# A change to a kernel

A Trainium2 kernel in raw Bass. Each change is traced through the code before it is run; then its result is given, and at the end why.

## The inputs

From the reference program:

~~~python
D_MODEL = 1024
BATCH = 1
SEQ = 256
DEPTH = 2
DEC_BATCH = 1
DEC_SEQ = 64
PAST_LEN = 512
CHUNK = 64
N_EVEN = (DEPTH + 1) // 2
N_ODD = DEPTH // 2
EPS = 1e-6
A_HEADS = 8
A_HEAD_DIM = 64
A_W = A_HEADS * A_HEAD_DIM
IDX_HEADS = 4
IDX_DIM = 64
TOPK_MAX = 256
Q_BLOCK = 64
N_BUCKETS = 32
MAX_DISTANCE = 128
B_HEADS = 4
B_KEY_DIM = 64
B_VAL_DIM = 128
B_KW = B_HEADS * B_KEY_DIM
B_VW = B_HEADS * B_VAL_DIM
B_GATE_RANK = 16
B_GATE_TAU = 16.0
C_HEADS = 8
C_HEAD_DIM = 128
C_W = C_HEADS * C_HEAD_DIM
CONV_WIDTH = 4
CONV_CH = 3 * C_W
D_FF = 2816
EVEN_SIZES = (A_W, A_W, A_W, IDX_HEADS * IDX_DIM, IDX_DIM, IDX_HEADS, B_KW, B_KW, B_VW, B_VW, B_GATE_RANK)
EVEN_IN = 3 * A_W + IDX_HEADS * IDX_DIM + IDX_DIM + IDX_HEADS + 2 * B_KW + 2 * B_VW + B_GATE_RANK
ODD_SIZES = (CONV_CH, C_W, C_HEADS, C_HEADS)
ODD_IN = CONV_CH + C_W + 2 * C_HEADS
kernel_name = 'streaming_dsa_gla_gdn_macaron_step'
~~~

The reference program's inputs, by name, type and shape:

~~~text
x_prompt: float32 [1, 256, 1024]
x_sample: float32 [1, 64, 1024]
cache_attn_k: float32 [1, 1, 512, 8, 64]
cache_attn_v: float32 [1, 1, 512, 8, 64]
cache_idx_k: float32 [1, 1, 512, 64]
state_gla: float32 [1, 1, 4, 64, 128]
state_delta: float32 [1, 1, 8, 128, 128]
state_conv: float32 [1, 1, 3, 3072]
ffn_norm: float32 [2, 2, 1024]
ffn_w_gate: float32 [2, 2, 1024, 2816]
ffn_w_up: float32 [2, 2, 1024, 2816]
ffn_w_down: float32 [2, 2, 2816, 1024]
mix_norm: float32 [2, 1024]
ev_w_in: float32 [1, 1024, 3412]
ev_q_norm: float32 [1, 64]
ev_k_norm: float32 [1, 64]
rel_bias: float32 [32, 8]
ev_gate_w2: float32 [1, 16, 256]
ev_gate_b2: float32 [1, 256]
ev_gla_norm: float32 [1, 128]
ev_w_out: float32 [1, 1024, 1024]
od_w_in: float32 [1, 1024, 4112]
od_conv_w: float32 [1, 4, 3072]
od_a_log: float32 [1, 8]
od_dt_bias: float32 [1, 8]
od_norm: float32 [1, 128]
od_w_out: float32 [1, 1024, 1024]
~~~

## The kernel

This version passes the check below. Parts that the changes do not touch are left out, as marked.

~~~python
from contextlib import ExitStack
import concourse.bass as bass
from concourse import mybir
ALU = mybir.AluOpType
ACT = mybir.ActivationFunctionType
F32 = mybir.dt.float32
F32R = mybir.dt.float32r
AX = mybir.AxisListType.X
P = 128
D = 1024
KT = D // P
TP, TS = 256, 64
T = TP + TS
# ... lines 14 to 16 left out
NCH = T // CH
# ... lines 18 to 20 left out
EPS = 1e-6
# ... lines 22 to 25 left out
A_H, A_D, A_PAIRS = 8, 64, 4
# ... lines 27 to 31 left out
C_H, C_D, C_PAIRS = 8, 128, 4
N_BUCKETS, MAX_DIST = 32, 128
# ... lines 34 to 46 left out
N_EV = 2 * len(EV_LOADS)
OD_TILES = list(range(8, 16)) + list(range(0, 8)) + list(range(16, 32))
N_OD = len(OD_TILES)
GU_FFN = [0, 22 + 14, 22 + 14 + 22, 22 + 14 + 22 + 22 + 16]
GU_EV = 22
# ... lines 52 to 57 stand in the diff
def bucket_runs():
    def bucket(rel):
        n, half = abs(rel), N_BUCKETS // 2
        exact = half // 2
        if n >= exact:
            j = max(j for j in range(half - exact + 1) if n ** exact >= exact ** exact * (MAX_DIST // exact) ** j)
            n = min(half - 1, exact + j)
        return n + (half if rel > 0 else 0)
# ... lines 66 to 73 left out
def build(nc, I, O):
    with ExitStack() as ctx:
# ... lines 76 to 79 left out
        PS = ctx.enter_context(nc.psum_tensor("PS", [P, 8 * 512], F32))
# ... lines 81 to 93 left out
        xT, _ = place("xT", KT, T)
# ... lines 95 to 102 left out
        rs, _ = place("rs", 1280)
# ... lines 104 to 110 left out
        def bank(b, n=512, at=0):
            return PS[:, b * 512 + at:b * 512 + at + n]
        def banks(b, m, n):
            return PS[:, b * 512:(b + m) * 512].rearrange("p (a c) -> p a c", a=m)[:, :, 0:n]
        def view(t, at, *dims):
            n = 1
            for d in dims:
                n *= d
            flat = t[:, at:at + n]
            if len(dims) == 1:
                return flat
            names = "abcd"[:len(dims)]
            return flat.rearrange(f"p ({' '.join(names)}) -> p {' '.join(names)}",
                                  **{n_: d for n_, d in zip(names, dims)})
        act = view(RA, 0, FT, T)
        squares = view(RA, 0, KT, T)
# ... lines 127 to 142 left out
        square = view(RB, n, T); n += T
# ... lines 144 to 193 left out
        Dm = view(RB, n, NCH, C_PAIRS, P); n += 2560
# ... lines 195 to 200 left out
        colG = view(RB, n, 2, NCH, C_PAIRS); n += 40
        egc = view(RB, n, NCH, C_PAIRS); n += 20
        ncol = view(RB, n, NCH, C_PAIRS); n += 20
        bhalf = view(RB, n, NCH, C_PAIRS); n += 20
        klc = view(RB, n, NCH, C_PAIRS); n += 20
# ... lines 206 to 209 left out
        cv = view(RB, n, 3, C_PAIRS, NCH, P); n += 24 * T
# ... lines 211 to 213 left out
        uT = view(RB, n, NCH, C_PAIRS, P); n += 2560
        At = view(RB, n, NCH, C_PAIRS, P); n += 2560
        Kl = view(RB, n, NCH, C_PAIRS, P); n += 2560
        lm_at = n
        Lm = view(RB, n, NCH, C_PAIRS, P); n += 2560
        Vb = Lm
        assert n <= high_at, n
        tT = view(RA, 0, NCH, C_PAIRS, P)
        yT = view(RA, 2560, NCH, C_PAIRS, P)
        vnew = view(RA, 5120, C_PAIRS, 2, P)
        Rr = view(RA, 6144, C_PAIRS, P)
# ... lines 225 to 236 left out
        tanh_g = view(rs, 0, 2, T)
        gated = view(rs, 640, 2, T)
# ... lines 239 to 263 left out
        sq_done, total_ready, norm_sum, norm_recip, norm_rstd, h_ready = (sem(s) for s in (
            "sq_done", "total_ready", "norm_sum", "norm_recip", "norm_rstd", "h_ready"))
        consts = sem("consts")
        params_in, x_in, caches_in, small_in, out_sem = (sem(s) for s in (
            "params_in", "x_in", "caches_in", "small_in", "out_sem"))
# ... lines 269 to 314 left out
                if DN_FFN[f] <= n < DN_FFN[f] + KT:
                    return lo_done, halves_before(f, FT + n - DN_FFN[f] + 1)
            return dn_done, n + 1
        X_FFN = [0, 16, 24, 40]
        X_EV, X_OD = 8, 32
# ... lines 320 to 326 stand in the diff
        s = {k: sem("ev_" + k) for k in names.split()}
        names = ("evac ab_in ab_pe conv th silu zero_v masks g1 g2 g_rows col_pe cols_ready row_pe "
                 "row_used dexp sq sum recip rstd kq_ready kk_pe kk_used kt_evac vt_pe "
                 "vt_evac t1 u1_pe u1_evac bm y_pe y_evac t_pe u_pe t_upd u_upd cs_pe cs_evac eg qe ks_pe r_ready "
                 "vn_pe vn_evac o_pe s_pe s_upd osq osum orecip orstd osp zt og states ds_in gexp spread")
# ... lines 332 to 334 left out
        def _(sp):
            def load_gu(n):
                if n >= 2:
                    sp.wait_ge(*gu_free(n - 2))
                for dst, src in gu_source(n):
                    sp.dma_start(dst, src).then_inc(gu_loaded[n % 2], 16)
            def load_dn(n):
                if n >= 2:
                    sp.wait_ge(*dn_free(n - 2))
                dst, src = dn_source(n)
                sp.dma_start(dst, src).then_inc(dn_loaded[n % 2], 16)
            def ffn(f, following):
                wg, wu = ffn_w(I["ffn_w_gate"], f), ffn_w(I["ffn_w_up"], f)
                with sp.Fori(1, FT // 2) as i:
                    for slot in range(2):
                        sp.wait_ge(lo_done, halves_before(f, slot - 1) + 4 * i)
                        for j, w in enumerate((wg, wu)):
                            dst = gu[:, slot, j * 1024:(j + 1) * 1024].rearrange("p (k c) -> p k c", k=KT)
                            sp.dma_start(dst, w[:, :, bass.ds(256 * i + P * slot, P)]).then_inc(gu_loaded[slot], 16)
# ... lines 354 to 359 left out
                with sp.Fori(1, KT // 2) as i:
                    for slot in range(2):
                        sp.wait_ge(lo_done, halves_before(f, FT + slot - 1) + 4 * i)
                        sp.dma_start(dn[:, slot, :].rearrange("p (k c) -> p k c", k=FT),
                                     wd[:, :, bass.ds(256 * i + P * slot, P)]).then_inc(dn_loaded[slot], 16)
# ... lines 365 to 370 stand in the diff
            sp.dma_start(ipn, I["cache_idx_k"][0, 0].rearrange("(t p) d -> p t d", p=P)).then_inc(caches_in, 16)
            sp.dma_start(Sg5,
                         I["state_gla"][0, 0].rearrange("(a b) d e -> a (b d) e", b=2).rearrange("a q e -> q a e")).then_inc(caches_in, 16)
            sp.dma_start(w2[0:B_RANK, :], I["ev_gate_w2"][0]).then_inc(caches_in, 16)
            ffn(0, GU_EV)
# ... lines 376 to 379 left out
            sp.wait_ge(gu_done, GU_EV + len(EV_LOADS))
# ... lines 381 to 385 left out
            sp.wait_ge(x_upd, X_FFN[1] + 2)
            sp.wait_ge(out_sem, 16 * 8)
            sp.dma_start(Sd[:, 1, :, :], I["state_delta"][0, 0].rearrange("h d e -> d h e")).then_inc(o["ds_in"], 16)
            ffn(2, GU_OD)
            sp.wait_ge(x_upd, X_OD + 2)
            for at, c0, width in ((0, 4 * D, 16), (16, 4 * D, 16), (32, 4 * D + C_H, C_H)):
                sp.dma_start(wab[:, :, at:at + width],
# ... lines 393 to 397 left out
            sp.wait_ge(gu_done, GU_OD + 16)
# ... lines 399 to 404 left out
        def _(pe):
            mm, tr = pe.matmul, pe.transpose
            def prologue():
                pe.wait_ge(consts, 1)
                pe.wait_ge(x_in, 32)
                for i in range(3):
                    rows = P if i < 2 else TS
                    for half in range(2):
                        for k in range(4):
                            ins = tr(bank(2 * i + half)[:, k * P:k * P + rows],
                                     xnat[0:rows, i, (4 * half + k) * P:(4 * half + k + 1) * P], ident[0:rows, 0:rows])
                        ins.then_inc(pro_pe, 1)
                pe.wait_ge(params_in, 16 * 11)
                tr(bank(6)[:, 0:54], rs[0:54, 0:P], ident[0:54, 0:54])
                tr(bank(6)[:, 54:150], rs[0:96, P:2 * P], ident[0:96, 0:96])
                tr(bank(6)[:, 150:222], rs[0:72, 2 * P:3 * P], ident[0:72, 0:72]).then_inc(pro_pe, 1)
            def norm(r):
                if r == 0:
                    pe.wait_ge(pro_evac, 7)
                    for k in range(KT):
                        if k % 2 == 0:
                            pe.wait_ge(sq_done, k // 2 + 1)
                        ins = mm(bank(6, T), ones[:, :], squares[:, k, :], start=(k == 0), stop=(k == KT - 1))
# ... lines 428 to 495 left out
            def even():
# ... lines 497 to 507 left out
                for l in range(len(EV_LOADS)):
# ... lines 509 to 514 left out
                        combine_x()
                    if l == 6:
                        raw_scores_y()
                    if l == 7:
                        combine_y()
# ... lines 520 to 527 stand in the diff
                attention()
                pe.wait_ge(s["ob_ready"], 4)
                pe.wait_ge(s["pv_evac"], 5)
                project_out(DN_EV, X_EV)
            def key_token_rows():
# ... lines 533 to 549 left out
            def combine_x():
                pe.wait_ge(s["raw_used"], 1)
                pe.wait_ge(s["dwi_ready"], 1)
# ... lines 553 to 561 left out
            def combine_y():
                pe.wait_ge(s["raw_used"], 2)
                pe.wait_ge(s["comb_used"], 1)
                weigh(4, bank(7)[CH:P, :], lambda p: rYS[:, p, 0:512])
                weigh(4, bank(4)[CH:P, 0:64], lambda p: rYS[:, p, 512:NK_S])
                weigh(1, bank(4)[0:CH, 128:256], lambda p: rY1[:, p, :], s["comb"])
            def head_sums(squared, free, n_free, done):
                pe.wait_ge(free, n_free)
                for p in range(4):
                    pe.wait_ge(squared, p + 1)
# ... lines 572 to 578 stand in the diff
            def token_rows():
                pe.wait_ge(s["ev_evac"], N_EV)
                pe.wait_ge(s["k_ready"], 4)
                pe.wait_ge(s["gate_used"], 1)
                for name, first, src, done in (("v", 0, T_V, s["vtr"]), ("k", 4, T_K, s["ktr"])):
# ... lines 584 to 589 left out
            def gla():
                pe.wait_ge(s["q_ready"], 8)
# ... lines 592 to 687 left out
                scores(4)
                turn(4)
                values(4)
            def odd():
                for l in range(16):
# ... lines 693 to 712 stand in the diff
                value_rows((4,))
                recurrence()
                pe.wait_ge(o["og"], NCH)
                project_out(DN_OD, X_OD)
            def gates():
# ... lines 718 to 730 left out
            def gate_rows(half):
                if half == 0:
                    pe.wait_ge(o["cols_ready"], 1)
                else:
                    pe.wait_ge(o["row_used"], 1)
                    pe.wait_ge(o["eg"], 1)
                for h in range(4):
                    ins = mm(bank(4 + h, T), ident[0:C_H, 4 * half + h:4 * half + h + 1].to_broadcast([C_H, P]),
                             growv(2)[0:C_H, :], start=True, stop=True)
# ... lines 740 to 747 stand in the diff
                             start=True, stop=True)
# ... lines 749 to 755 stand in the diff
                             ident[:, :], start=True, stop=True)
                ins.then_inc(o["spread"], 1)
            def kview(p, c):
                return cv[:, 1, p, c, :]
            def qview(p, c):
                return cv[:, 0, p, c, :]
            def key_products():
                pe.wait_ge(o["kq_ready"], 4)
                for c in range(NCH):
# ... lines 765 to 767 left out
                    for p in range(C_PAIRS):
# ... lines 769 to 772 left out
            def first_inverse():
                for c in range(NCH):
                    pe.wait_ge(o["t1"], c + 1)
                    if c == 0:
                        pe.wait_ge(o["kt_evac"], NCH)
                    else:
                        pe.wait_ge(o["u1_evac"], c)
                    for p in range(C_PAIRS):
                        ins = tr(bank(7)[:, p * P:(p + 1) * P], tT[:, c, p, :], ident[:, :])
                    ins.then_inc(o["u1_pe"], 1)
            def double_inverse(level):
                def y(c):
# ... lines 785 to 790 left out
                    for p in range(C_PAIRS):
                        ins = mm(bank(4 + m % 2)[:, p * P:(p + 1) * P], Dm[:, c, p, :], uT[:, c, p, :], start=True, stop=True)
                    ins.then_inc(o["y_pe"], 1)
                def tu(c):
# ... lines 795 to 798 left out
                    if level < 4:
                        if m:
                            pe.wait_ge(o["t_upd"], m)
                        for p in range(C_PAIRS):
# ... lines 803 to 806 left out
                    for p in range(C_PAIRS):
                        ins = mm(bank(7)[:, p * P:(p + 1) * P], tT[:, c, p, :], yT[:, c, p, :], start=True, stop=True)
                    ins.then_inc(o["u_pe"], 1)
                if level == 0:
                    pe.wait_ge(o["u1_evac"], NCH)
# ... lines 812 to 817 left out
            def value_rows(chunks):
                for c in chunks:
# ... lines 820 to 824 left out
                    for p in range(C_PAIRS):
                        ins = tr(bank(c % 4)[:, p * P:(p + 1) * P], cv[:, 2, p, c, :], ident[:, :])
                    ins.then_inc(o["vt_pe"], 1)
            def out_sums(n_):
                pe.wait_ge(o["osq"], n_ + 1)
                for p in range(C_PAIRS):
# ... lines 831 to 833 left out
            def out_rstd(n_):
# ... lines 835 to 837 left out
                for p in range(C_PAIRS):
# ... lines 839 to 841 left out
            def recurrence():
                pe.wait_ge(o["u_upd"], 5 * NCH)
                pe.wait_ge(o["vt_evac"], NCH)
                pe.wait_ge(o["qe"], C_PAIRS)
# ... lines 846 to 848 left out
                for n_, c in enumerate(CHUNK_ORDER):
# ... lines 850 to 854 left out
                    for p in range(C_PAIRS):
# ... lines 856 to 863 left out
                    for p in range(C_PAIRS):
                        ins = mm(bank(1)[:, p * P:(p + 1) * P], uT[:, c, p, :], Rr[:, p, :], start=True, stop=True)
# ... lines 866 to 869 left out
                    for p in range(C_PAIRS):
# ... lines 871 to 877 left out
                    for p in range(C_PAIRS):
# ... lines 879 to 895 left out
            def epilogue():
                pe.wait_ge(x_upd, X_FFN[3] + 2 + KT)
                for i in range(3):
                    rows = P if i < 2 else TS
                    for half in range(2):
                        for k in range(4):
                            ins = tr(bank(2 * i + half)[0:rows, k * P:(k + 1) * P],
                                     xT[:, 4 * half + k, i * P:i * P + rows], ident[:, :])
# ... lines 904 to 914 left out
        def _(sc):
            act_ = sc.activation
            steps = [0]
            def link(ins):
                steps[0] += 1
                ins.then_inc(act_step, 1)
                sc.wait_ge(act_step, steps[0])
            def copy(out, in_, scale=1.0):
                return act_(out, in_, ACT.Copy, scale=scale)
            def prologue():
# ... lines 925 to 930 left out
                for r0, r1, at, src in rows:
                    sc.dma_start(rs[r0:r1, at:at + P], src).then_inc(params_in, 16)
                for row, name in ((C_QN, "ev_q_norm"), (C_KN, "ev_k_norm")):
                    for par in range(2):
                        sc.dma_start(rs[row:row + 1, par * A_D:(par + 1) * A_D], I[name]).then_inc(params_in, 16)
# ... lines 936 to 939 left out
                for i in range(3):
                    n_ = P if i < 2 else TS
                    for half in range(2):
                        sc.wait_ge(pro_pe, 2 * i + half + 1)
                        copy(xT[:, 4 * half:4 * half + 4, i * P:i * P + n_],
                             bank(2 * i + half).rearrange("p (k c) -> p k c", k=4)[:, :, 0:n_]).then_inc(pro_evac, 1)
                sc.wait_ge(pro_pe, 7)
                copy(cols[:, 0:222], bank(6, 222)).then_inc(pro_evac, 1)
            def root(r):
                sc.wait_ge(norm_recip, r + 1)
                act_(rstd, rstd, ACT.Sqrt).then_inc(norm_rstd, 1)
            def split_gate_up(f, slot, c, i):
# ... lines 952 to 965 left out
                for j in range(2):
                    copy(w_parts[:, slot, 0, j * 1024:(j + 1) * 1024], gu[:, slot, j * 1024:(j + 1) * 1024])\
                        .then_inc(hi_done, 1)
            def split_down(f, slot, m, i):
# ... lines 970 to 975 left out
                for j in range(2):
                    w = slice(j * FT * P // 2, (j + 1) * FT * P // 2)
                    copy(w_parts[:, slot, 0, w], dn[:, slot, w]).then_inc(hi_done, 1)
            def split_mix(n, t):
# ... lines 980 to 984 left out
                for half in range(2):
                    if t >= 2 and half == 0:
# ... lines 987 to 989 left out
                    copy(w_mix[:, j, 0, half * 512:(half + 1) * 512].rearrange("p (k c) -> p k c", k=4),
                         raw[:, 4 * half:4 * half + 4, :]).then_inc(mix_hi, 1)
            def h_high(r, h32):
                for k in range(KT):
                    sc.wait_ge(h_made, KT * (r // 3) + k + 1)
                    copy(h_hi[:, k, :], h32[:, k, :]).then_inc(h_hi_done, 1)
            def ffn(f, gain, x_base):
                def tanh(slot, c, i):
                    sc.wait_ge(scaled, FT * f + 1 + c + 2 * i)
# ... lines 999 to 1009 stand in the diff
                with sc.Fori(0, FT // 2 - 1) as i:
                    split_gate_up(f, 0, 2, i)
                    tanh(1, 1, i)
                    split_gate_up(f, 1, 3, i)
# ... lines 1014 to 1022 left out
            def even():
                split_mix(GU_EV, 0)
                split_mix(GU_EV, 1)
                for p in range(A_PAIRS):
                    sc.wait_ge(s["kct_pe"], p + 1)
                    copy(kcT[:, p, :], bank(p)).then_inc(s["kct_evac"], 1)
                sc.wait_ge(s["kct_pe"], 5)
                copy(kiT[0:IDX_D, TP:TP + PAST], bank(7)[0:IDX_D, :])
                copy(kiT[IDX_D:P, TP:TP + PAST], bank(7)[0:IDX_D, :]).then_inc(s["kct_evac"], 1)
                root(NORM_EV)
                h_high(NORM_EV, h32_even)
                for l, tiles in enumerate(EV_LOADS):
                    for j, done in ((0, gu_half), (1, gu_done)):
# ... lines 1036 to 1039 left out
                        if T_VB <= t < T_VB + 4:
                            dst = vbx[:, (t - T_VB) // 2, :, (t % 2) * CH:(t % 2 + 1) * CH]
                            copy(dst, bank(t % 4, T).rearrange("p (c t) -> p c t", t=CH)).then_inc(s["ev_evac"], 1)
                        else:
                            copy(pr[0:w, t, :], bank(t % 4, T)[0:w, :]).then_inc(s["ev_evac"], 1)
# ... lines 1045 to 1049 left out
                    if l == 5:
                        for p in range(4):
                            sc.wait_ge(s["ev_evac"], T_Q + p + 1)
                            act_(sqE[:, p, :], pr[:, T_Q + p, :], ACT.Square).then_inc(s["qsq"], 1)
# ... lines 1054 to 1059 left out
                    if l == 9:
                        sc.wait_ge(s["qsum"], 1)
                        for p in range(4):
                            act_(sqE[:, p, :], pr[:, T_K + p, :], ACT.Square).then_inc(s["ksq"], 1)
                        sc.wait_ge(s["qk_recip"], 1)
                        act_(rs[:, 0:4 * T], rs[:, 0:4 * T], ACT.Sqrt).then_inc(s["qk_rstd"], 1)
                    if l == 11:
                        sc.wait_ge(s["qk_recip"], 2)
                        act_(rs[:, 0:4 * T], rs[:, 0:4 * T], ACT.Sqrt).then_inc(s["qk_rstd"], 1)
                sc.wait_ge(s["g_neg"], 1)
                link(act_(gx2, gx2, ACT.Exp))
                act_(gx2, gx2, ACT.Ln, bias=1.0).then_inc(s["g_ln"], 1)
                for name, dst, first in (("v", vtok, 0), ("k", ktok, 4)):
                    for i in range(3):
                        n_ = P if i < 2 else TS
                        sc.wait_ge(s[name + "tr"], i + 1)
                        copy(dst[0:n_, i, :], bank(first + i)[0:n_, :]).then_inc(s[name + "tok_evac"], 1)
# ... lines 1077 to 1084 left out
                copy(vp, PS[:, 0:1280].rearrange("p (u e) -> p u e", e=P)).then_inc(s["vp_evac"], 1)
                sc.wait_ge(s["kl_pe"], 1)
                copy(kl_bd, PS[:, 1536:2816].rearrange("p (a c e) -> p a c e", a=2, e=P)).then_inc(s["kl_evac"], 1)
                sc.wait_ge(s["go_pe"], 1)
                for p in range(B_PAIRS):
                    copy(oT[:, 4 + 2 * p:6 + 2 * p, :].rearrange("p a (c t) -> p c a t", t=CH),
# ... lines 1091 to 1093 left out
                act_(sqE, oT[:, 4:8, :], ACT.Square).then_inc(s["gsq"], 1)
# ... lines 1095 to 1097 left out
                act_(rs[:, 0:4 * T], rs[:, 0:4 * T], ACT.Sqrt).then_inc(s["grstd"], 1)
# ... lines 1099 to 1104 left out
                def turned(b):
# ... lines 1106 to 1109 left out
                    for kt, bk in enumerate([[4], [5], [4, 5], [4, 5], [5, 6, 7, 0, 1]][b]):
                        w = min(P, nk - kt * P)
                        ins = copy(pT[0:w, pt_slot(b) + kt, :], bank(bk)[0:w, :])
# ... lines 1113 to 1124 left out
            def odd():
                def tile_out(t):
# ... lines 1127 to 1130 left out
                    if t < 24:
                        if t >= 4:
                            sc.wait_ge(o["conv"], t - 3)
                        copy(qp[:, t % 4, 3:259], bank(t % 4, TP))
                        copy(qp[:, t % 4, 262:326], bank(t % 4)[:, TP:T]).then_inc(o["evac"], 1)
                    else:
                        copy(zT[:, t - 24, :], bank(t % 4, T)).then_inc(o["evac"], 1)
# ... lines 1138 to 1142 left out
                def square(g):
                    sc.wait_ge(o["silu"], 4 * g + 4)
                    if g:
                        sc.wait_ge(o["sum"], g)
                    act_(sq4, group(g), ACT.Square).then_inc(o["sq"], 1)
                def root(g):
                    sc.wait_ge(o["recip"], g + 1)
                    act_(hcol[:, g, :], hcol[:, g, :], ACT.Sqrt).then_inc(o["rstd"], 1)
# ... lines 1151 to 1155 left out
                    link(act_(growv(1)[0:C_H, :], growv(1)[0:C_H, :], ACT.Exp))
                    act_(growv(1)[0:C_H, :], growv(1)[0:C_H, :], ACT.Ln, bias=1.0).then_inc(o["g2"], 1)
                for t in range(N_OD):
                    tile_out(t)
                    if t == 1:
# ... lines 1161 to 1204 stand in the diff
                        sc.wait_ge(o["y_pe"], m + 1)
                        if level:
                            sc.wait_ge(o["u_pe"], m - NCH + 1)
                        copy(yT[:, c, :, :], bank(4 + m % 2).rearrange("p (a c) -> p a c", a=4)).then_inc(o["y_evac"], 1)
                sc.wait_ge(o["bm"], 25)
                for c in range(NCH):
                    sc.wait_ge(o["vt_pe"], c + 1)
                    for p in range(C_PAIRS):
                        ins = copy(Vb[:, c, p, :], bank(c % 4)[:, p * P:(p + 1) * P], bhalf[:, c, p:p + 1])
# ... lines 1214 to 1219 left out
                for n_, c in enumerate(CHUNK_ORDER):
# ... lines 1221 to 1223 left out
                    for par in range(2):
                        h = slice(par * CH, (par + 1) * CH)
                        ins = copy(vnew[h, :, par, :], bank(1)[h, :].rearrange("p (a e) -> p a e", a=4))
# ... lines 1227 to 1231 left out
                    copy(oT[:, :, c * CH:(c + 1) * CH], bank(2).rearrange("p (h t) -> p h t", t=CH))
                    act_(sqO, bank(2), ACT.Square).then_inc(o["osq"], 1)
                root_out(NCH - 1)
                sc.wait_ge(o["cs_pe"], 1)
                copy(csr[0:6, 0:2048], PS[0:6, 0:2048])
                copy(csr[0:6, 2048:3072], PS[0:6, 3072:4096]).then_inc(o["cs_evac"], 1)
            def epilogue():
                for i in range(3):
                    n_ = P if i < 2 else TS
                    for half in range(2):
                        sc.wait_ge(pro_pe, 7 + 2 * i + half + 1)
                        copy(ytok[0:n_, i, half * 512:(half + 1) * 512], bank(2 * i + half)[0:n_, :])\
# ... lines 1244 to 1253 left out
            root(NORM_OD)
# ... lines 1255 to 1260 left out
        def _(ve):
            tt, ts, stt, cp = ve.tensor_tensor, ve.tensor_scalar, ve.scalar_tensor_tensor, ve.tensor_copy
            steps = [0]
            def link(ins):
                steps[0] += 1
                ins.then_inc(dve_step, 1)
                ve.wait_ge(dve_step, steps[0])
            def mean_square_recip(r):
                ve.wait_ge(norm_sum, r + 1)
                link(ts(rstd, bank(6, T), 1.0 / D, EPS, ALU.mult, ALU.add))
                ve.reciprocal(rstd, rstd).then_inc(norm_recip, 1)
                ve.wait_ge(norm_rstd, r + 1)
            def norm(r, gain, h32, h_lo_):
                mean_square_recip(r)
                for k in range(KT + 1):
                    if k < KT:
                        stt(h32[:, k, :], xT[:, k, :], cols[:, gain + k:gain + k + 1], rstd, ALU.mult, ALU.mult)\
# ... lines 1278 to 1282 left out
            def split(f, raw, slot, c, i):
                for j in range(2):
                    half = raw[:, slot, j * raw.shape[2] // 2:(j + 1) * raw.shape[2] // 2]
                    w = slice(j * raw.shape[2] // 2, (j + 1) * raw.shape[2] // 2)
                    ve.wait_ge(hi_done, halves_before(f, c) + 1 + j + 4 * i)
                    tt(w_parts[:, slot, 1, w], half, w_parts[:, slot, 0, w].bitcast(F32), ALU.subtract).then_inc(lo_done, 1)
            def ffn(f, gain):
                act_hi_32 = act_hi[:, :].bitcast(F32)
                mids = (2 * FT + KT) * f
                def activate(slot, c, i):
# ... lines 1293 to 1297 left out
                    stt(gated[:, slot, :], tanh_g[:, slot, :], 1.0, gated[:, slot, :], ALU.add, ALU.mult)\
# ... lines 1299 to 1307 left out
                def residual(slot, m, i):
# ... lines 1309 to 1312 left out
                    stt(xm, tanh_g[:, slot, :], 0.25, xm, ALU.mult, ALU.add).then_inc(x_upd, 1)
                xf = xT[:, :, :].rearrange("p k t -> p (k t)")
                for k in range(KT):
                    ve.wait_ge(h_hi_done, KT * NORM_FFN[f] + k + 1)
                    stt(h_lo[:, k, :], xT[:, k, :], cols[:, gain + k:gain + k + 1], h_hi[:, k, :].bitcast(F32),
# ... lines 1318 to 1338 left out
            def residual(base_dn):
                for m in range(KT):
                    ve.wait_ge((dn_half, dn_done)[m % 2], half_count(base_dn, m))
                    tt(xT[:, m, :], bank(4 + m % 2, T), xT[:, m, :], ALU.add).then_inc(x_upd, 1)
# ... lines 1343 to 1346 left out
            def even():
# ... lines 1348 to 1370 left out
                tt(dwi, istk.unsqueeze(1).to_broadcast([P, 10, CH]),
                   wcol.rearrange("p c a -> p (c a)").unsqueeze(2).to_broadcast([P, 10, CH]), ALU.mult)\
                    .then_inc(s["dwi_ready"], 1)
# ... lines 1374 to 1377 left out
                def penalty(pen, work):
                    ts(pen[0:CH, :], work, TAKEN, -BIG, ALU.not_equal, ALU.mult)
                    return ts(pen[CH:P, :], work, TAKEN, -BIG, ALU.not_equal, ALU.mult)
# ... lines 1381 to 1384 left out
                cp(workX[0:CH, 0:192], bank(7)[0:CH, 0:192]).then_inc(s["comb_used"], 1)
                ve.wait_ge(s["comb_used"], 1)
# ... lines 1387 to 1390 left out
                cp(workY[CH:P, 0:512], bank(7)[CH:P, :])
                cp(workY[CH:P, 512:NK_S], bank(4)[CH:P, 0:64])
                cp(workY[0:CH, 0:128], bank(4)[0:CH, 128:256]).then_inc(s["comb_used"], 1)
                ve.wait_ge(s["comb_used"], 2)
                take8(workY, TOP_P // 8)
# ... lines 1396 to 1402 stand in the diff
                take8(workY, left // 2)
                ve.wait_ge(s["qk_rstd"], 1)
                ve.wait_ge(s["zero"], 2)
                for p in range(A_PAIRS):
                    for par in range(2):
                        h = slice(par * A_D, (par + 1) * A_D)
                        ins = stt(qbd[h, :, p, par * CH:(par + 1) * CH],
                                  pr[h, T_Q + p, :].rearrange("p (c t) -> p c t", t=CH), cols[h, C_QN:C_QN + 1],
                                  rs[h, p * T:(p + 1) * T].rearrange("p (c t) -> p c t", t=CH), ALU.mult, ALU.mult)
                        ins.then_inc(s["q_ready"], 1)
                ve.wait_ge(s["q_ready"], 8)
                head_rstd(s["ksum"], 2)
                take8(workY, left - left // 2)
                link(penalty(penS, workY[CH:P, :]))
                ve.wait_ge(s["qk_rstd"], 2)
                for p in range(A_PAIRS):
                    stt(pr[:, T_K + p, :], pr[:, T_K + p, :], cols[:, C_KN:C_KN + 1], rs[:, p * T:(p + 1) * T],
                        ALU.mult, ALU.mult).then_inc(s["k_ready"], 1)
                ve.wait_ge(s["gate_pe"], 1)
                for j in range(2):
                    ins = ts(gx[:, j, :], bank(4 + j, T), cols[:, C_B2 + j:C_B2 + j + 1], None, ALU.add)
                ins.then_inc(s["gate_used"], 1)
                ve.wait_ge(s["gate_used"], 1)
                stt(gx2, gx, -1.0, gx, ALU.mult, ALU.min).then_inc(s["g_neg"], 1)
                ve.wait_ge(s["g_ln"], 1)
                link(stt(gx, gx, 0.0, gx2, ALU.min, ALU.subtract))
                for p in range(B_PAIRS):
                    for c in range(NCH):
                        w = slice(c * CH, (c + 1) * CH)
                        ins = ve.tensor_tensor_scan(gB[:, p, w], ones[:, 0:CH], gx[:, p, w], 0.0, ALU.mult, ALU.add)
# ... lines 1433 to 1460 left out
                for c in (4, 0, 1, 2, 3):
                    src, dst = (5, 6) if c == 4 else (c, c + 1)
                    for p in range(B_PAIRS):
                        u = p * NCH + c
                        ins = stt(Sg(dst)[:, p, :], Sg(src)[:, p, :], es[:, p, c:c + 1], PS[:, u * P:(u + 1) * P],
                                  ALU.mult, ALU.add)
# ... lines 1467 to 1470 left out
                link(ts(view(rs, 0, 4, T), banks(0, 4, T), 1.0 / B_V, EPS, ALU.mult, ALU.add))
                ve.reciprocal(rs[:, 0:4 * T], rs[:, 0:4 * T]).then_inc(s["grecip"], 1)
# ... lines 1473 to 1475 left out
                stt(th, th, 1.0, pr[:, T_RB:T_RB + 4, :].rearrange("p a b -> p (a b)"), ALU.add, ALU.mult)
                link(stt(oT[:, 4:8, :], oT[:, 4:8, :], cols[:, C_GLA:C_GLA + 1], view(rs, 0, 4, T), ALU.mult, ALU.mult))
# ... lines 1478 to 1480 left out
                def logits(b):
# ... lines 1482 to 1488 left out
                    if b < 4:
# ... lines 1490 to 1492 left out
                        ins = stt(L, src, A_D ** -0.5, biasT[:, :, k0:NK_S], ALU.mult, ALU.add)
                    else:
                        nk = NK_S
                        stt(L[:, :, 0:512], PS[:, 0:2048].rearrange("p (a c) -> p a c", a=4), A_D ** -0.5,
                            biasT[:, :, 0:512], ALU.mult, ALU.add)
                        ins = stt(L[:, :, 512:NK_S], bank(4, 256).rearrange("p (a c) -> p a c", a=4), A_D ** -0.5,
                                  biasT[:, :, 512:NK_S], ALU.mult, ALU.add)
                    ins.then_inc(s["l_done"], 1)
                    ve.wait_ge(s["l_done"], b + 1)
                    if b:
                        pen = (None, pen1, pen2, pen3, penS)[b]
                        link(tt(L, L, pen.unsqueeze(1).to_broadcast([P, A_PAIRS, nk]), ALU.add))
                    link(ve.tensor_reduce(mx[:, b, 0, :], L, AX, ALU.max))
                    ts(mx[:, b, 1, :], mx[:, b, 0, :], -1.0, None, ALU.mult).then_inc(s["nmx"], 1)
# ... lines 1507 to 1512 left out
                def heads_out(b):
                    ve.wait_ge(s["pv_pe"], b + 1)
                    for par in range(2):
                        h = slice(par * A_D, (par + 1) * A_D)
# ... lines 1517 to 1538 left out
            def odd():
# ... lines 1540 to 1543 left out
                ts(g[3], bank(4, T)[32:32 + C_H, :], -80.0, -1.0, ALU.max, ALU.mult)
                link(ts(g[0], bank(4, T)[0:C_H, :], cols[0:C_H, 223:224], None, ALU.add))
                stt(g[1], g[0], -1.0, g[0], ALU.mult, ALU.min).then_inc(o["g1"], 1)
                ve.wait_ge(o["g2"], 1)
                link(ts(g[3], g[3], 1.0, None, ALU.add))
                ve.reciprocal(g[3], g[3])
                link(stt(g[0], g[0], 0.0, g[1], ALU.max, ALU.add))
                link(ts(g[0], g[0], cols[0:C_H, 224:225], -1.0, ALU.mult, ALU.mult))
                for c in range(NCH):
                    w = slice(c * CH, (c + 1) * CH)
                    ins = ve.tensor_tensor_scan(g[2][:, w], ones[0:C_H, 0:CH], g[0][:, w], 0.0, ALU.mult, ALU.add)
                ins.then_inc(o["g_rows"], 1)
                def conv(t):
# ... lines 1557 to 1563 left out
                    link(ts(c_, buf[:, 0:323], cols[:, C_CONV + tile_:C_CONV + tile_ + 1], None, ALU.mult))
                    for j in range(1, 4):
                        at = C_CONV + 24 * j + tile_
                        ins = stt(c_, buf[:, j:j + 323], cols[:, at:at + 1], c_, ALU.mult, ALU.add)
# ... lines 1568 to 1570 left out
                def silu(t):
# ... lines 1572 to 1574 left out
                    for c0, c1, at in ((0, 4, 0), (4, 5, TP + 3)):
                        ins = stt(dst[:, c0:c1, :], th2[:, t % 2, at:at + CH * (c1 - c0)].rearrange("p (c t) -> p c t", t=CH),
                                  1.0, cring[:, t % 4, at:at + CH * (c1 - c0)].rearrange("p (c t) -> p c t", t=CH),
                                  ALU.add, ALU.mult)
                    ins.then_inc(o["silu"], 1)
                def columns():
                    ve.wait_ge(o["col_pe"], 1)
                    for par in range(2):
                        ins = cp(colG[par * CH:(par + 1) * CH, :, :, :].rearrange("p w c a -> p (w c) a"),
                                 bank(6, 80)[0:CH, :].rearrange("p (u h) -> p u h", h=8)[:, :, par:8:2])
                    ins.then_inc(o["cols_ready"], 1)
                    ve.wait_ge(o["cols_ready"], 1)
                    ts(bhalf, colG[:, 1, :, :], 0.5, None, ALU.mult)
                def differences(half):
                    ve.wait_ge(o["row_pe"], half + 1)
                    if half == 0:
                        ve.wait_ge(o["masks"], 1)
                    cp(gl[:, 4 * half:4 * half + 4, :],
                       banks(4, 4, T).rearrange("p h (c t) -> p h c t", t=CH)[:, :, :, CH - 1])
                    for pp in range(2):
                        p = 2 * half + pp
                        for c in range(NCH):
                            row = banks(4 + 2 * pp, 2, T)[:, :, c * CH:(c + 1) * CH]
                            for dst, mask in ((At, maskI), (Dm, maskS)):
                                ins = stt(dst[:, c, p, :].rearrange("p (a t) -> p a t", a=2), row, colG[:, 0, c, p:p + 1],
                                          mask.rearrange("p (a t) -> p a t", a=2), ALU.subtract, ALU.add)
                    if half == 1:
# ... lines 1602 to 1606 left out
                    ins.then_inc(o["row_used"], 1)
                def head_rstd(g_):
                    ve.wait_ge(o["sum"], g_ + 1)
                    link(ts(hcol[:, g_, :], bank(7)[:, 10 * g_:10 * g_ + 10], 0.25, EPS, ALU.mult, ALU.add))
                    ve.reciprocal(hcol[:, g_, :], hcol[:, g_, :]).then_inc(o["recip"], 1)
                def unit_heads(g_):
                    ve.wait_ge(o["spread"], g_ + 1)
                    scale = 0.5 if g_ < 2 else 0.5 * C_D ** -0.5
                    c_ = group(g_)
                    stt(c_, c_, scale, PS[:, 2048:2048 + 4 * T], ALU.mult, ALU.mult).then_inc(o["kq_ready"], 1)
                    ve.wait_ge(o["kq_ready"], g_ + 1)
                for t in range(24):
# ... lines 1619 to 1646 stand in the diff
                for c in range(NCH):
                    ve.wait_ge(o["kk_pe"], c + 1)
                    for p in range(C_PAIRS):
                        ins = stt(Lm[:, c, p, :], bank(4)[:, p * P:(p + 1) * P], colG[:, 1, c, p:p + 1], Dm[:, c, p, :],
                                  ALU.mult, ALU.mult)
# ... lines 1652 to 1654 left out
                ve.wait_ge(o["eg"], 2)
                for p in range(C_PAIRS):
                    c_ = cv[:, 0, p, :, :].rearrange("p c (a t) -> p c a t", a=2)
                    tt(c_, c_, expG[:, 2 * p:2 * p + 2, :].rearrange("p a (c t) -> p c a t", t=CH), ALU.mult)\
                        .then_inc(o["qe"], 1)
                for c in range(NCH):
                    ve.wait_ge(o["kk_used"], 2 * NCH)
                    link(tt(tT[:, c, :, :], Lm[:, c, :, :], lev[:, 0:1, :].to_broadcast([P, C_PAIRS, P]), ALU.mult))
                    tt(tT[:, c, :, :], ident[:, :].unsqueeze(1).to_broadcast([P, C_PAIRS, P]), tT[:, c, :, :],
                       ALU.subtract).then_inc(o["t1"], 1)
                for level in range(5):
                    for c in range(NCH):
                        m = level * NCH + c
                        ve.wait_ge(o["u_pe"], m + 1)
                        if level == 0:
                            ve.wait_ge(o["t1"], NCH)
                            ve.wait_ge(o["u1_evac"], NCH)
# ... lines 1672 to 1675 left out
                        tt(uT[:, c, :, :], uT[:, c, :, :], bank(7).rearrange("p (a c) -> p a c", a=4), ALU.subtract)\
                            .then_inc(o["u_upd"], 1)
                def out_norm(n_):
                    ve.wait_ge(o["osum"], n_ + 1)
                    link(ts(ocol[:, n_, :], bank(7)[:, 4 * n_:4 * n_ + 4], 1.0 / C_D, EPS, ALU.mult, ALU.add))
# ... lines 1681 to 1688 left out
                for n_, c in enumerate(CHUNK_ORDER):
# ... lines 1690 to 1693 left out
                    for p in range(C_PAIRS):
                        ins = stt(Rr[:, p, :], bank(0)[:, p * P:(p + 1) * P], ncol[:, c, p:p + 1], Vb[:, c, p, :],
                                  ALU.mult, ALU.add)
# ... lines 1697 to 1702 left out
                    for h in range(C_H):
                        ins = stt(state_after(c)[:, h, :], state_before(c)[:, h, :], es8[:, h, c:c + 1],
                                  bank(3 + h // 4)[:, (h % 4) * P:(h % 4 + 1) * P], ALU.mult, ALU.add)
                    ins.then_inc(o["s_upd"], 1)
                    if n_ == 0:
                        ve.wait_ge(o["zt"], 1)
                        link(stt(zth, zth, 1.0, zT, ALU.add, ALU.mult))
# ... lines 1710 to 1727 left out
        def _(po):
            steps = [0]
            def link(ins):
                steps[0] += 1
                ins.then_inc(pool_step, 1)
                po.wait_ge(pool_step, steps[0])
# ... lines 1734 to 1763 left out
            def squares_of(r, x_base):
                for k in range(KT):
                    po.wait_ge(x_upd, x_base - KT + k + 3)
                    if k:
                        link(po.tensor_tensor(square, xT[:, k, :], xT[:, k, :], ALU.mult))
                        ins = po.tensor_tensor(total, total, square, ALU.add)
                    else:
                        ins = po.tensor_tensor(total, xT[:, k, :], xT[:, k, :], ALU.mult)
# ... lines 1772 to 1774 left out
            def split_mix(n, t):
                j = t % 2
                raw = gu[:, n % 2, :].rearrange("p (k c) -> p k c", k=KT)[:, :, j * P:(j + 1) * P]
                for half in range(2):
                    w = slice(half * 512, (half + 1) * 512)
                    po.wait_ge(mix_hi, mix_halves(n) + 2 * j + half + 1)
                    po.tensor_tensor(w_mix[:, j, 1, w].rearrange("p (k c) -> p k c", k=4),
                                     raw[:, 4 * half:4 * half + 4, :],
# ... lines 1783 to 1837 left out
            for level in range(5):
                for c in range(NCH):
# ... lines 1840 to 1844 left out
                    po.tensor_tensor(Dm[:, c, :, :], Lm[:, c, :, :],
                                     lev[:, level + 1:level + 2, :].to_broadcast([P, C_PAIRS, P]), ALU.mult)\
# ... lines 1847 to 1879 left out
~~~

## The check

Each version is built for the chip and then run in the instruction-level simulator with its race detector on. The run must end, and the outputs must be finite and agree with the reference within bounds. A version can fail by a data race, a semaphore race, a deadlock, NaN or inf, wrong values, a read of memory that it has not written, or a refusal by the build. The simulator fills memory that was never written with NaN and refuses most reads of bytes that still belong to an earlier tile.

## Change 1, to the kernel above

~~~diff
--- before.py
+++ after.py
@@ -52,6 +52,7 @@
 GU_OD = 80
 DN_FFN = [0, 12, 20, 32]
 DN_EV, DN_OD = 8, 28
+SUMS_AFTER, RSTD_AFTER = (6, 7, 9, 10), (8, 9, 11, 12)
 CHUNK_ORDER = (0, 4, 1, 2, 3)
 N_GU = 118
 N_DN = 40
@@ -320,7 +321,7 @@
         NORM_FFN = [0, 2, 3, 5]
         NORM_EV, NORM_OD = 1, 4
         names = ("ev_evac kct_pe kct_evac kw_pe kw_evac idx_prep raw raw_used comb "
-                 "comb_used dwi_ready qsq ksq qsum ksum qk_recip qk_rstd q_ready k_ready gate_pe gate_used g_neg "
+                 "comb_used qk_read dwi_ready qsq ksq qsum ksum qk_recip qk_rstd q_ready k_ready gate_pe gate_used g_neg "
                  "g_ln g_args g_exps bds_ready zero ktr ktok_evac vtr vtok_evac ga_pe abd_ready vp_pe vp_evac "
                  "kl_pe kl_evac su_pe sg_ready go_pe go_evac gsq gsum grecip grstd sil_t ob_ready qk_pe l_done nmx "
                  "exps_done p_ready pt_pe pt_evac pv_pe pv_evac bias_out bias_in")
@@ -365,6 +366,7 @@
             sp.dma_start(xnat[:, 0:2, :], I["x_prompt"][0].rearrange("(i p) d -> p i d", p=P)).then_inc(x_in, 16)
             sp.dma_start(xnat[0:TS, 2, :], I["x_sample"][0]).then_inc(x_in, 16)
             load_gu(0)
+            sp.wait_ge(params_in, 16 * 11)
             load_gu(1)
             sp.dma_start(kcn, I["cache_attn_k"][0, 0].rearrange("(t p) h d -> p t (h d)", p=P)).then_inc(caches_in, 16)
             sp.dma_start(vcache, I["cache_attn_v"][0, 0].rearrange("(t p) h d -> p t (h d)", p=P)).then_inc(caches_in, 16)
@@ -520,8 +522,8 @@
                     if l == 8:
                         head_sums(s["qsq"], s["comb_used"], 2, s["qsum"])
                     if l == 9:
-                        head_sums(s["ksq"], s["qk_recip"], 1, s["ksum"])
-                    if l == 10:
+                        head_sums(s["ksq"], s["qk_read"], 1, s["ksum"])
+                    if l == 12:
                         gate()
                 token_rows()
                 gla()
@@ -572,7 +574,7 @@
                     ins = mm(bank(4 + p, T), halves[:, :], sqE[:, p, :], start=True, stop=True)
                 ins.then_inc(done, 1)
             def gate():
-                pe.wait_ge(s["qk_recip"], 2)
+                pe.wait_ge(s["qk_read"], 2)
                 for j in range(2):
                     ins = mm(bank(4 + j, T), w2[0:B_RANK, j * P:(j + 1) * P], pr[0:B_RANK, T_AB, :], start=True, stop=True)
                 ins.then_inc(s["gate_pe"], 1)
@@ -693,20 +695,19 @@
                     project_in(GU_OD + l, 2 * l, h_lo_odd, o["evac"])
                     if l == 0:
                         gates()
-                    if l == 1:
+                    if l == 2:
                         gate_columns()
-                    if l == 2:
+                    if l == 3:
                         gate_rows(0)
-                    if l == 3:
+                    if l == 5:
                         gate_rows(1)
-                    if l in (5, 6, 8, 9):
-                        key_sums((5, 6, 8, 9).index(l))
-                    if l in (7, 8, 10, 11):
-                        key_rstd((7, 8, 10, 11).index(l))
-                    if l == 12:
+                    if l in SUMS_AFTER:
+                        key_sums(SUMS_AFTER.index(l))
+                    if l in RSTD_AFTER:
+                        key_rstd(RSTD_AFTER.index(l))
+                    if l == 13:
                         key_products()
-                    if l == 14:
-                        first_inverse()
+                first_inverse()
                 value_rows(range(4))
                 for level in range(5):
                     double_inverse(level)
@@ -740,8 +741,7 @@
                 ins.then_inc(o["row_pe"], 1)
             def key_sums(g):
                 if g == 0:
-                    pe.wait_ge(o["row_used"], 2)
-                    pe.wait_ge(o["eg"], 2)
+                    pe.wait_ge(o["cols_ready"], 1)
                 pe.wait_ge(o["sq"], g + 1)
                 for u in range(10):
                     ins = mm(bank(7)[:, 10 * g + u:10 * g + u + 1], sq4[:, u * P:(u + 1) * P], ones[:, 0:1],
@@ -749,7 +749,10 @@
                 ins.then_inc(o["sum"], 1)
             def key_rstd(g):
                 pe.wait_ge(o["rstd"], g + 1)
-                if g:
+                if g == 0:
+                    pe.wait_ge(o["row_used"], 2)
+                    pe.wait_ge(o["eg"], 2)
+                else:
                     pe.wait_ge(o["kq_ready"], g)
                 for u in range(10):
                     ins = mm(PS[:, 2048 + u * P:2048 + (u + 1) * P], hcol[:, g, u:u + 1].to_broadcast([P, P]),
@@ -999,11 +1002,12 @@
                     act_(tanh_g[:, slot, :], gated[:, slot, :], ACT.Tanh, scale=0.5).then_inc(tanh_done, 1)
                 if f == 0:
                     sc.wait_ge(pro_evac, 7)
-                    for j in range(4):
-                        act_(squares[:, 2 * j:2 * j + 2, :], xT[:, 2 * j:2 * j + 2, :], ACT.Square).then_inc(sq_done, 1)
                 sc.wait_ge(x_upd, x_base + 2)
                 for k in range(KT):
                     copy(h_hi[:, k, :], xT[:, k, :], cols[:, gain + k:gain + k + 1]).then_inc(h_hi_done, 1)
+                if f == 0:
+                    for j in range(4):
+                        act_(squares[:, 2 * j:2 * j + 2, :], xT[:, 2 * j:2 * j + 2, :], ACT.Square).then_inc(sq_done, 1)
                 split_gate_up(f, 1, 1, 0)
                 root(NORM_FFN[f])
                 tanh(0, 0, 0)
@@ -1161,44 +1165,33 @@
                         gates()
                     if t and t <= 24:
                         silu_tanh(t - 1)
-                    if t == 3:
+                    if t == 6:
                         sc.wait_ge(o["cols_ready"], 1)
                         act_(egc, colG[:, 0, :, :], ACT.Exp).then_inc(o["gexp"], 1)
-                    if t in (6, 8):
-                        half = t // 2 - 3
+                    if t in (8, 12):
+                        half = t // 4 - 2
                         sc.wait_ge(o["row_pe"], half + 1)
                         act_(expG[:, 4 * half:4 * half + 4, :], banks(4, 4, T), ACT.Exp).then_inc(o["eg"], 1)
-                    if t == 9:
+                    if t == 14:
                         sc.wait_ge(o["row_used"], 2)
                         act_(es8, gl, ACT.Exp)
                         act_(klc, klc, ACT.Exp)
                         act_(Dm, Dm, ACT.Exp, scale=-1.0)
                         act_(At, At, ACT.Exp).then_inc(o["dexp"], 1)
-                    if t == 11:
-                        square(0)
-                    if t == 13:
-                        root(0)
-                        square(1)
-                    if t == 15:
-                        root(1)
-                    if t == 17:
-                        square(2)
-                    if t == 19:
-                        root(2)
-                        square(3)
-                    if t == 21:
-                        root(3)
-                    if t == 25:
+                    if t in (9, 14, 16, 20):
+                        square((9, 14, 16, 20).index(t))
+                    if t in (15, 17, 21, 23):
+                        root((15, 17, 21, 23).index(t))
+                    if t == 28:
                         for c in range(NCH):
                             sc.wait_ge(o["kk_pe"], c + 1)
                             for p in range(C_PAIRS):
                                 ins = copy(Kl[:, c, p, :], bank(6)[:, p * P:(p + 1) * P], klc[:, c, p:p + 1])
                             ins.then_inc(o["kt_evac"], 1)
-                    if t == 29:
-                        sc.wait_ge(o["qe"], C_PAIRS)
-                        for c in range(NCH):
-                            sc.wait_ge(o["u1_pe"], c + 1)
-                            copy(uT[:, c, :, :], bank(7).rearrange("p (a c) -> p a c", a=4)).then_inc(o["u1_evac"], 1)
+                sc.wait_ge(o["qe"], C_PAIRS)
+                for c in range(NCH):
+                    sc.wait_ge(o["u1_pe"], c + 1)
+                    copy(uT[:, c, :, :], bank(7).rearrange("p (a c) -> p a c", a=4)).then_inc(o["u1_evac"], 1)
                 for level in range(5):
                     for c in range(NCH):
                         m = level * NCH + c
@@ -1396,7 +1389,8 @@
                 penalty(pen1, workY[0:CH, 0:128])
                 def head_rstd(summed, n_):
                     ve.wait_ge(summed, 1)
-                    link(ts(view(rs, 0, 4, T), banks(4, 4, T), 1.0 / A_D, EPS, ALU.mult, ALU.add))
+                    ts(view(rs, 0, 4, T), banks(4, 4, T), 1.0 / A_D, EPS, ALU.mult, ALU.add).then_inc(s["qk_read"], 1)
+                    ve.wait_ge(s["qk_read"], n_)
                     ve.reciprocal(rs[:, 0:4 * T], rs[:, 0:4 * T]).then_inc(s["qk_recip"], 1)
                 left = TOP_S // 8 - TOP_P // 8
                 head_rstd(s["qsum"], 1)
@@ -1619,28 +1613,18 @@
                     conv(t)
                     if t:
                         silu(t - 1)
-                    if t == 2:
+                    if t == 5:
                         columns()
-                    if t == 4:
+                    if t == 8:
                         differences(0)
-                    if t == 6:
+                    if t == 12:
                         differences(1)
-                    if t == 12:
-                        head_rstd(0)
-                    if t == 14:
-                        head_rstd(1)
-                    if t == 16:
-                        unit_heads(0)
-                    if t == 18:
-                        unit_heads(1)
-                        head_rstd(2)
-                    if t == 20:
-                        head_rstd(3)
-                    if t == 22:
-                        unit_heads(2)
-                    if t == 23:
-                        unit_heads(3)
+                    if t in (14, 16, 20, 22):
+                        head_rstd((14, 16, 20, 22).index(t))
+                    if t in (18, 20, 23):
+                        unit_heads((18, 20, 23).index(t))
                 silu(23)
+                unit_heads(3)
                 ve.wait_ge(o["gexp"], 1)
                 stt(ncol, egc, -1.0, colG[:, 1, :, :], ALU.mult, ALU.mult)
                 ve.wait_ge(o["dexp"], 1)
~~~

### Trace

1. Hunks in order.
- Constants: `SUMS_AFTER = (6, 7, 9, 10)`, `RSTD_AFTER = (8, 9, 11, 12)`.
- New semaphore `qk_read`.
- SP: `wait_ge(params_in, 16 * 11)` before `load_gu(1)`.
- PE even: key head sums wait on `qk_read` 1; `gate()` moves from l 10 to 12 and waits on `qk_read` 2 (banks 4 to 7).
- PE odd: columns l 1→2, rows l 2→3 and 3→5, sums and rstd moved, products l 12→13, `first_inverse()` after the loop.
- `key_sums`: `row_used` 2 and `eg` 2 replaced by `cols_ready` 1. `key_rstd(0)` takes those two waits.
- ACT FFN 0: the squares come after the `h_hi` copies.
- ACT odd: exps at t 6, 8, 12, 14; squares at 9, 14, 16, 20; roots at 15, 17, 21, 23; `Kl` copies at 28; `uT` copies after the loop.
- DVE even: `ts` increments `qk_read`, then waits.
- DVE odd: columns t=5, differences 8 and 12, rstd 14, 16, 20, 22, unit heads 18, 20, 23 and after the loop.

2. SP wait. ACT issues the parameter loads, and PE's prologue already waits for the same 176. Can SP block them? `load_gu(0)` and both x loads are issued earlier, and the printed ACT issues wait on nothing later from SP. ACT lines 925 to 930 and 936 to 939 are left out. No cycle is visible.

3. `qk_read`. The first `head_rstd` reads banks 4 to 7 in `ts(view(rs...), banks(4, 4, T)...)` and increments to 1 on completion. PE's ksum matmuls wait for 1, so the bank read is finished. The reciprocal is in place in `rs` and no longer touches PSUM. `ve.wait_ge(s["qk_read"], n_)` with n_=1, then 2, replaces the link before the reciprocal. The second `ts` writes `rs` only after `q_ready` 8, so the q readers are finished. `gate()` overwrites banks 4 and 5 after `qk_read` 2, which is after the last ksum read. DVE performs that read before it waits on `gate_pe`, so the chain has no cycle.

4. FFN 0 squares. Does PE need them before ACT can reach them? PE's norm waits on `sq_done` 1 to 4. ACT first waits `pro_evac` 7 and `x_upd`, then copies `h_hi`. Neither printed wait depends on the norm's sum, and `root(NORM_FFN[f])` still follows the squares. The writes to `squares` remain after `pro_evac` 7. This closes as far as printed lines go.

5. Odd schedule, early part. PE pass l produces tiles 2l and 2l+1. Columns: PE after l=2 (tiles to 5), DVE at t=5, ACT `egc` at t=6 after `cols_ready`. Rows 0: PE after l=3 waits `cols_ready` 1; ACT and DVE read at t=8, whose tile comes from l=4, and PE is free to run l=4. Rows 1: PE after l=5 waits `row_used` 1 and `eg` 1, both available at t=8. These trips advance.

6. Bank 7 around `key_sums(0)`. `gate_rows(1)` writes `bank(4 + h, T)` for h=0..3, so h=3 fills bank 7, columns 0 to 319, and raises `row_pe` to 2. Two readers follow. ACT at t=12 runs `act_(expG[:, 4:8...], banks(4, 4, T), ACT.Exp)`, which includes bank 7, and raises `eg` to 2. DVE at t=12 runs `differences(1)`: `cp(gl..., banks(4, 4, T)...)`, then for pp=1 `banks(6, 2, T)`, again with bank 7, ending in `row_used` 2.
After l=6 PE runs `key_sums(0)`, whose u=0..9 matmuls write `bank(7)[:, 0:10]`. These columns lie inside chunk c=0 of the row that both readers want.

7. Does any wait of `key_sums(0)` cover those readers? `cols_ready` 1 dates from DVE t=5. `sq` 1 comes from ACT `square(0)` at t=9, before ACT reaches t=12. It waits only for `silu` 4, which DVE completes in `silu(3)` at t=4. So both can be met while t=12 is still ahead on both engines. Could PE's pass l=6 supply the order? The body of `project_in` is left out, but tile 12 is produced by that pass, and ACT's t=12 body begins with `tile_out(12)`, which needs it. Thus the t=12 exp cannot be a condition of tile 12 in l=6 without a cycle. The later `eg` 2 and `row_used` 2 waits stand in `key_rstd(0)`, after l=8, too late for sums 0 and also for `key_sums(1)` after l=7. Nothing orders PE's writes to bank 7 with ACT's or DVE's reads. The Trainium skill's PSUM page says that a TensorE write and an ACT or DVE access in one bank and quadrant need a semaphore between them, even at disjoint columns. Here the columns are the same, and a late reader would also take sums of squares for gate values.

8. Is the old order recovered by data? `head_rstd(0)` at DVE t=14 reads the sums after its own t=12 work, but it does not delay PE's write. The conflict stands.

9. Later trips. Square 1 at t=14 needs `sum` 1 from l=6; root 0 at t=15 needs `recip` 1 from DVE t=14; `key_rstd(0)` after l=8 needs `rstd` 1. Unit 0 at t=18 has its tile from l=9 before `key_rstd(1)` waits `kq_ready` 1. Sums 3 after l=10 need `sq` 4 from t=20, whose tile is in l=10. `key_rstd(2)` after l=11 needs `kq_ready` 2 from t=20, and `key_rstd(3)` after l=12 needs `kq_ready` 3 from t=23. These advance. `unit_heads(3)` after DVE's loop gives `kq_ready` 4 to the products.

10. `key_products()` after l=13: tiles up to 27 exist. ACT copies bank 6 into `Kl` at t=28, after `tile_out(28)`, whose tile belongs to l=14. Does PE need `kt_evac` inside the products? Each of five chunks uses the same bank 6, since ACT reads `bank(6)` for every c, so reuse needs such a wait. Lines 765 to 767, where it would stand, are left out. If it is there, PE waits for ACT at c=1 while ACT waits for tile 28: a hang. Before the change, t=25 matched l=12. This is a strong second suspicion, but it lies later in execution.

11. Weighing. The bank 7 conflict rests on printed lines: the waits moved out of `key_sums` leave the write after l=6 unordered with the t=12 reads. It is met around l=6, well before the likely hang at l=13. The race detector is expected to report the bank 7 access first; a deadlock is the main alternative.

Verdict before the run: it fails with a data race (chance of passing: 3 in 100).

### Result

The version failed with a data race.

~~~text
PsumBankConflict: PSUM bank conflict (core 0): DVE READ(PS) and the earlier Activation READ(PS) both use PSUM bank 4, partitions 0-31, and nothing orders them: the earlier instruction is Activation instruction #528 and engine DVE is only synchronized with Activation instructions through #527.
Prior Instruction I-6486 : ACT Activation wait:S[od_row_pe]>=1 out=[dt.float32@RB_54_set+11544:[[29300, 128], [1, 1280]]] in=[dt.float32@PS_set+2048:[[4096, 128], [512, 4], [1, 320]], 0, 1, 0] func=ActivationFunctionType.Exp  update:S[od_eg]++1
Current Instruction I-8218 : DVE TensorCopy wait:S[od_masks]>=1 out=[dt.float32@RB_54_set+28880:[[29300, 128], [1, 20]]] in=[dt.float32@PS_set+2111:[[4096, 128], [512, 4], [64, 5]]] 
~~~

## Trying a fix

The reader on DVE, `cp(gl...)` of `differences(0)` (PS+2111 is bank 4, column 63), has no order with ACT's half 0 exp. ACT used to come two tiles later, likely behind conv progress awaited in `silu_tanh`; now both stand at t=8, and half 1 at t=12. `row_used` half+1 orders them and keeps the schedule. The same slip: `key_sums(0)` needs `row_used` 2 and `eg` 2. `square(1)` and `square(2)` now precede `root(0)` and `root(1)`, so later sums can write bank 7 during `head_rstd`; `recip` g closes that. `square(0)` passed ahead of the `row_pe` 2 wait; t=12 restores it. After l=13 the products likely need `kt_evac`, while ACT's copies at t=28 need a tile of l=14; t=27 suits.

~~~diff
--- before.py
+++ after.py
@@ -742,5 +742,8 @@
             def key_sums(g):
                 if g == 0:
-                    pe.wait_ge(o["cols_ready"], 1)
+                    pe.wait_ge(o["row_used"], 2)
+                    pe.wait_ge(o["eg"], 2)
+                else:
+                    pe.wait_ge(o["recip"], g)
                 pe.wait_ge(o["sq"], g + 1)
                 for u in range(10):
@@ -1172,4 +1175,5 @@
                         half = t // 4 - 2
                         sc.wait_ge(o["row_pe"], half + 1)
+                        sc.wait_ge(o["row_used"], half + 1)
                         act_(expG[:, 4 * half:4 * half + 4, :], banks(4, 4, T), ACT.Exp).then_inc(o["eg"], 1)
                     if t == 14:
@@ -1179,9 +1183,9 @@
                         act_(Dm, Dm, ACT.Exp, scale=-1.0)
                         act_(At, At, ACT.Exp).then_inc(o["dexp"], 1)
-                    if t in (9, 14, 16, 20):
-                        square((9, 14, 16, 20).index(t))
+                    if t in (12, 14, 16, 20):
+                        square((12, 14, 16, 20).index(t))
                     if t in (15, 17, 21, 23):
                         root((15, 17, 21, 23).index(t))
-                    if t == 28:
+                    if t == 27:
                         for c in range(NCH):
                             sc.wait_ge(o["kk_pe"], c + 1)
~~~

Each exp now follows the DVE reads of its half, and every key-sum write follows the last readers of bank 7. The waits need only available tiles: sums 0 to 3 follow l=6, 7, 9 and 10, while their newest partners stand at t=12, 14, 16 and 20. Tile 27 exists after l=13. A pass is likely; the remaining risk is an order lost in left-out buffer placements or in the late inverse. Chance of passing: 79 in 100.

The patched version passed the check.

The pass confirms that the hunks together clear the check; none was run alone, and the patched version was not run on a chip. The patch cures the fault and keeps most of the later schedule. `square(0)` at t=12 adds an order that no printed line calls for; it guards a left-out buffer placement by guess. The t=27 move and the account of `silu_tanh` also rest on left-out lines. Moving ACT's second exp to t=14 instead would not fit these waits: `key_sums(0)` after l=6 waits for `eg` 2, and tile 14 comes from l=7.

## Why change 1 failed

The deciding rule is in the message and in the Trainium skill's PSUM page: two engines may not use one bank and quadrant at once, reads against reads included. A shared wait on PE's `row_pe` orders both readers behind PE, but not with each other. Before the change, the gap of two trips likely protected these lines, through waits that are left out. The page measured an error and mostly wrong data for such readers, so on a chip the results could be wrong whenever the two overlap.

The trace in hindsight. The trace reached the right outcome by another cause: PE's `key_sums(0)` in bank 7. Step 5 held the real pair, "ACT and DVE read at t=8", and tested only progress. Step 11, "report the bank 7 access first", is false. Step 7, "also for `key_sums(1)`", misleads, since that call is already ordered after both t=12 readers: it waits for `sq` 2, which ACT gives at t=14 after its `row_used` 2 wait.

The `key_sums(0)` race looks real from the code (not run alone); the patched version's `row_used` 2 and `eg` 2 waits close it for both readers. Unseen by the trace, `key_sums(1)` could also meet `head_rstd(0)` in bank 7, `key_sums(2)` could meet `head_rstd(1)`, and `key_sums(3)` could meet `head_rstd(2)`, since `square(3)` at t=20 also precedes `root(2)` at t=21; the `recip` waits close all three. Step 10's hang rested on left-out lines and stays unsettled; t=27 avoids it.

To carry over. When a schedule change moves two engines' accesses to the same PSUM bank and quadrant, check that one still waits, directly or through other waits, for the other's completion; a shared wait on the producer does not order them with each other, and two reads still conflict.
